# A change to a kernel

A Trainium2 kernel in raw Bass. Each change is traced through the code before it is run; then its result is given, and at the end why.

## The inputs

From the reference program:

~~~python
D_MODEL = 1024
BATCH = 1
SEQ = 256
DEPTH = 2
GRID_W = 64
CTX_LEN = 256
NORM_EPS = 1e-6
ROPE_THETA = 10000.0
Q_BLOCK = 128
GDN_HEADS = 8
GDN_DK = 64
GDN_DV = 64
GDN_CONV = 5
GDN_CHUNK = 64
GDN_QK_W = GDN_HEADS * GDN_DK
GDN_V_W = GDN_HEADS * GDN_DV
MLA_HEADS = 8
MLA_NOPE = 64
MLA_ROPE = 32
MLA_V = 64
MLA_Q_LORA = 256
MLA_KV_LORA = 128
NA_HEADS = 8
NA_DIM = 64
NA_WIN_H = 8
NA_WIN_W = 16
NA_W = NA_HEADS * NA_DIM
GQA_HEADS = 8
GQA_KV_HEADS = 2
GQA_DIM = 64
D_FF = -(-(8 * D_MODEL) // (3 * 256)) * 256
EVEN_SPLITS = (2 * GDN_QK_W + GDN_V_W, GDN_V_W, 2 * GDN_HEADS, 2 * GDN_HEADS, MLA_Q_LORA, MLA_KV_LORA, MLA_ROPE)
ODD_SPLITS = (NA_W, NA_W, NA_W, GQA_HEADS * GQA_DIM, GQA_KV_HEADS * GQA_DIM, GQA_KV_HEADS * GQA_DIM)
IN_EVEN = sum(EVEN_SPLITS)
IN_ODD = sum(ODD_SPLITS)
MIX_EVEN = GDN_V_W + MLA_HEADS * MLA_V
MIX_ODD = NA_W + GQA_HEADS * GQA_DIM
N_EVEN = (DEPTH + 1) // 2
N_ODD = DEPTH // 2
HEAD_DIM = 64
ATTN_WIDTH = D_MODEL // 2
KV_HEADS = 2
def setup_inputs(seed=0):
    out = dict(first_inputs(seed))
    for name, value in second_inputs(seed + 1).items():
        if name != "x":
            out[name + "_2"] = value
    return out
def setup_inputs(seed=0):
    import zlib
    import numpy as np
    out = dict(_drawn_inputs(seed))
    spreads = {}
    factors = {'mla_q_norm': 4.703,
     'mla_kv_norm': 2.98,
     'na_rpb': 12.351,
     'gqa_q_norm': 4.458,
     'gqa_k_norm': 4.477,
     'conv_ln_b_2': 4.665,
     'gdn_out_norm': 2.921}
    for name, (base, spread) in spreads.items():
        noise = np.random.default_rng([zlib.crc32(name.encode()), seed]).standard_normal(out[name].shape)
        drawn = base * np.exp(spread * noise) if base else spread * noise
        out[name] = jnp.asarray(drawn.astype(out[name].dtype))
    for name, factor in factors.items():
        out[name] = (out[name] * factor).astype(out[name].dtype)
    return out
~~~

## The kernel

This version passes the check below. Parts that the changes do not touch are left out, as marked.

~~~python
from contextlib import ExitStack
import concourse.bass as bass
from concourse import mybir
import numpy as np
F32 = mybir.dt.float32
I32 = mybir.dt.int32
ALU = mybir.AluOpType
ACT = mybir.ActivationFunctionType
AX = mybir.AxisListType.X
P = 128
D = 1024
KT = D // P
S = 256
T2 = 2 * S
GRID = 64
# ... lines 16 to 20 left out
HEADS = 8
# ... lines 22 to 27 left out
def columns(width, start=0):
    return [list(range(start + P * i, start + P * (i + 1))) for i in range(width // P)]
EVEN_ODD = [0, 2, 4, 6, 1, 3, 5, 7]
def even_in_columns():
    ab = [[2048 + 8 * i + h for i in range(4) for h in EVEN_ODD] + [-1] * 32 + list(range(2464, 2496)) + [-1] * 32]
    return columns(2048) + ab + columns(256, 2080) + columns(128, 2336)
# ... lines 34 to 36 left out
def pack_tiles(w, tiles, rows=None):
    rows = np.arange(w.shape[0]) if rows is None else rows
    out = []
    for t in tiles:
        t = np.array(t)
        b = np.zeros((len(rows), P), np.float32)
        b[:, t >= 0] = w[rows][:, t[t >= 0]]
        out.append(b.reshape(-1, P, P))
    return np.concatenate(out)
def pack_rows(w, tiles):
    b = pack_tiles(w, tiles)
# ... lines 48 to 51 left out
def weight_blocks(x):
    out = []
    mods = [pack_rows(x["w_mod"][i], columns(512, 512 * n)) for i in range(2) for n in range(12)]
    out += mods[:4]
    out.append(pack_tiles(x["w_in_even"][0], even_in_columns()))
    out += mods[4:]
    kv = x["mla_w_kv_up"][0]
    out.append(pack_tiles(x["mla_w_q_up"][0], [list(range(96 * h, 96 * h + 96)) + [-1] * 32 for h in range(HEADS)]))
    out.append(pack_tiles(kv, [[128 * h + i for h in (2 * j, 2 * j + 1) for i in range(64)] for j in range(4)]))
    out.append(pack_tiles(kv, [[128 * h + 64 + i for h in (2 * j, 2 * j + 1) for i in range(64)] for j in range(4)]))
    out.append(pack_tiles(x["w_out_even"][0], columns(D)))
    for i in range(2):
        if i == 1:
            w = x["w_in_odd"][0]
            out.append(pack_tiles(w, columns(512)))
            out.append(pack_tiles(w, paired(1536)))
            out.append(pack_tiles(w, columns(512, 512)))
            out.append(pack_tiles(w, columns(128, 2048)))
            out.append(pack_rows(w, columns(512, 1024)))
            out.append(pack_rows(w, columns(128, 2176)))
            rows = np.concatenate([np.arange(512)] + [np.array(t) for t in paired(512)])
            out.append(pack_tiles(x["w_out_odd"][0], columns(D), rows))
        out.append(interleaved(pack_tiles(x["w_ffn_gate"][i], columns(FF)), pack_tiles(x["w_ffn_up"][i], columns(FF)), KT))
        out.append(pack_tiles(x["w_ffn_down"][i], columns(D)))
# ... lines 76 to 87 stand in the diff
        pool = np.zeros((256, 256), np.float32)
        for g in range(4):
            pool[64 * g:64 * g + 64, 64 * g:64 * g + 64] = x["pool_w_2"][i, g]
        out.append(np.stack([pool[:P, :P], pool[P:, P:]]))
        rows = np.concatenate([np.array(t) for t in paired(0)] + [np.arange(512, 1024)])
        out.append(pack_tiles(x["w_out_2"][i], columns(D), rows))
        out.append(pack_tiles(x["w_up_2"][i], columns(FF2)))
        out.append(pack_tiles(x["w_down_2"][i], columns(D)))
        out.append(pack_tiles(x["ple_gate_2"][i], columns(D)))
        out.append(pack_tiles(x["ple_proj_2"][i], columns(D)))
# ... lines 98 to 112 left out
def constant_parts():
# ... lines 114 to 118 left out
    c["mirror"] = same & (i % CHUNK == CHUNK - 1 - j % CHUNK)
# ... lines 120 to 123 left out
    for d in range(2):
        for lv in range(6):
            b = 1 << lv
            lo, hi = (i, j) if d == 0 else (j, i)
            levels.append((i // (2 * b) == j // (2 * b)) & (lo % (2 * b) < b) & (hi % (2 * b) >= b))
# ... lines 129 to 147 left out
    col, kc = GRID - 1 - (q % GRID), np.arange(GRID)[None, :]
    start = np.clip(col - 8, 0, GRID - 16)
# ... lines 150 to 152 left out
    c["half_pi"] = np.full((P, 1), np.pi / 2)
    c["eps"] = np.full((P, 1), EPS)
    c["ln_eps"] = np.full((P, 1), LN_EPS)
# ... lines 156 to 162 left out
VECTOR_SIZES = {
    "cond": 16, "b_mod": 96, "g_pre_mix": 16, "g_post_mix": 16, "g_pre_ffn": 16, "g_post_ffn": 16,
    "gdn_conv": 60, "gdn_out_norm": 1, "mla_q_norm": 2, "mla_kv_norm": 1, "gqa_q_norm": 1, "gqa_k_norm": 1,
    "norm_mix_pre": 16, "conv_dw": 2 * 2 * CONV, "conv_b": 4, "conv_ln_g": 4, "conv_ln_b": 4, "pool_scale": 4,
    "norm_mix_post": 16, "norm_mlp_pre": 16, "norm_mlp_post": 16,
}
def vector_parts(x):
# ... lines 170 to 183 left out
    for n in ("norm_mix_pre", "conv_b", "conv_ln_g", "conv_ln_b", "pool_scale", "norm_mix_post", "norm_mlp_pre", "norm_mlp_post"):
        v[n] = cols(x[n + "_2"])
    return v
class Counter:
    def __init__(self, sem):
        self.sem, self.n = sem, 0
    def reserve(self, k):
        b = self.n
        self.n += k
        return b
def need(eng, deps):
    for sig, count in deps:
        if count > 0:
            eng.wait_ge(sig.sem, count)
class Plan:
    ENGINES = ("sync", "gpsimd", "scalar", "vector", "tensor")
    def __init__(self, nc, ctx, const_at, vector_at, n_blocks):
# ... lines 201 to 205 left out
        self.const = self.sbuf("constants", sum(n for _, n in const_at.values()))
        self.vec = self.sbuf("vector_params", sum(n for _, n in vector_at.values()))
        self.ring = self.sbuf("weight_ring", RING * CB * P).rearrange("p (r n) -> p r n", r=RING)
        self.psum = ctx.enter_context(nc.psum_tensor("banks", [P, 8, 512], F32))
        self.chunk_arrived = [self.counter(f"chunk_arrived_{i}") for i in range(RING)]
# ... lines 211 to 213 left out
        self.steps = {"vector": self.counter("vector_order"), "scalar": self.counter("scalar_order")}
    def sbuf(self, name, n, dt=F32):
        return self.ctx.enter_context(self.nc.sbuf_tensor(name, [P, n], dt))[:, :]
    def counter(self, name):
        if name not in self.counters:
            self.counters[name] = Counter(self.ctx.enter_context(self.nc.semaphore(name)))
        return self.counters[name]
# ... lines 221 to 228 left out
    def next_blocks(self, n, done):
# ... lines 230 to 241 left out
    def add(self, **programs):
        self.programs.append(programs)
# ... lines 244 to 251 left out
def matmul_stage(K, n_m, n_k, rhs, T, evac, deps, who=None, k_ready=None, rows=None, name="product", banks=(0, 1, 2, 3)):
    who = who or (lambda m: "scalar")
    made, out = K.counter("products"), {e: K.counter(f"taken_out_by_{e}") for e in ("scalar", "vector")}
    b = made.reserve(n_m)
    after = []
    for m in range(n_m):
        e = out[who(m)]
        after.append((e, e.reserve(1) + 1))
    first = [K.next_blocks(n_k, (made, b + m + 1)) for m in range(n_m)]
    nb = len(banks)
    def tensor(pe):
        need(pe, deps)
        for m in range(n_m):
            if m >= nb:
                need(pe, [after[m - nb]])
            lo, hi = rows(m) if rows else (0, P)
            for k in range(n_k):
                if m == 0 and k_ready:
                    need(pe, k_ready(k))
                K.arrived(pe, first[m] + k)
                mm = pe.matmul(K.psum[lo:hi, banks[m % nb], 0:T], K.block(first[m] + k)[:, lo:hi], rhs(k), start=(k == 0), stop=(k == n_k - 1))
            mm.then_inc(made.sem, 1)
    def taker(mine):
        def program(eng):
            for m in range(n_m):
                if who(m) == mine:
                    lo, hi = rows(m) if rows else (0, P)
                    eng.wait_ge(made.sem, b + m + 1)
                    evac(eng, m, K.psum[lo:hi, banks[m % nb], 0:T]).then_inc(out[mine].sem, 1)
        return program
    K.add(tensor=tensor, scalar=taker("scalar"), vector=taker("vector"))
    last = {}
    for sig, count in after:
        last[sig.sem.name if hasattr(sig.sem, "name") else id(sig)] = (sig, count)
    return list(last.values())
def token_stage(K, n_k, width, lhs, n_t, evac, deps, banks=(0, 1, 2, 3)):
    made, out = K.counter("products"), K.counter("taken_out_by_scalar")
    b, e = made.reserve(1), out.reserve(n_t)
    n = -(-width // P)
    first = K.next_blocks(n_k * n, (made, b + 1))
    def tensor(pe):
        need(pe, deps)
        for k in range(n_k):
            K.arrived(pe, first + k * n)
            for t in range(n_t):
                mm = pe.matmul(K.bank(banks[t], width), lhs(k, t), K.block(first + k * n, n)[:, 0:width], start=(k == 0), stop=(k == n_k - 1))
        mm.then_inc(made.sem, 1)
    def scalar(act):
        act.wait_ge(made.sem, b + 1)
        for t in range(n_t):
            evac(act, t, K.bank(banks[t], width)).then_inc(out.sem, 1)
    K.add(tensor=tensor, scalar=scalar)
    return [(out, e + n_t)]
def scale_stage(K, groups, T, lhs, scale, apply, deps, eps="eps", n_apply=None, src_ready=None):
# ... lines 306 to 309 left out
    def scalar(act):
        need(act, deps)
        i = 0
        for g, tiles in enumerate(groups):
            for t, src in enumerate(tiles):
# ... lines 315 to 318 left out
                act.activation(K.square[:, i % K.n_square, 0:T], src, ACT.Square).then_inc(squared.sem, 1)
# ... lines 320 to 323 left out
            act.activation(K.root[:, g % 2, 0:T], K.bank(4 + g % 2, T), ACT.Sqrt, bias=K.c(eps), scale=scale).then_inc(rooted.sem, 1)
# ... lines 325 to 340 left out
    K.add(scalar=scalar, tensor=tensor, vector=vector)
# ... lines 342 to 362 left out
    K.add(scalar=scalar)
# ... lines 364 to 377 left out
class Modulation:
    def __init__(self, K, layer, n, silu, mod, product_bank, turned_bank):
        self.K, self.layer, self.n, self.silu, self.mod = K, layer, n, silu, mod
# ... lines 381 to 393 left out
    def keep(self, act):
# ... lines 395 to 397 left out
        act.activation(self.row, self.K.bank(self.banks[0]), ACT.Copy).then_inc(self.sig[1].sem, 1)
# ... lines 399 to 403 left out
    def add(self, dve):
        need(dve, self.after(2))
        bias = self.K.v("b_mod").rearrange("p (l m) -> p l m", l=2)[:, self.layer, 4 * self.n:4 * self.n + 4]
        two = self.K.bank(self.banks[1]).rearrange("p (j c x) -> p j c x", j=4, c=2)[:, :, :, 0]
        dve.tensor_tensor(out=self.mod[:, self.layer, 4 * self.n:4 * self.n + 4, :], in0=two, in1=bc(bias, 2, 2), op=ALU.add).then_inc(self.sig[3].sem, 1)
# ... lines 409 to 426 left out
    K.add(tensor=tensor, scalar=scalar, vector=vector)
# ... lines 428 to 434 left out
    K.add(vector=vector)
    return [(sig, b + 1)]
def attention_stage(K, units, length, n_q, scale, q, k, values, bias, out, deps, buf, place="ident"):
# ... lines 438 to 443 left out
    def tensor(pe):
        need(pe, deps)
        def score(i):
# ... lines 447 to 449 left out
            ps = K.bank(i % 2, length)
# ... lines 451 to 477 left out
    def scalar(act):
        for i in range(n + 1):
            if i < n:
# ... lines 481 to 483 left out
                act.activation(prob[:, i % 2, 0:length], K.bank(i % 2, length), ACT.Exp, bias=small[:, 2 + i % 2:3 + i % 2], scale=scale).then_inc(probed.sem, 1)
            if i >= 1:
# ... lines 486 to 490 left out
                act.activation(probT[:, u % 2, 0:nk, t * P:t * P + P], K.bank(2 + j % 2, length).rearrange("p (k n) -> p k n", k=nk), ACT.Copy).then_inc(turned_out.sem, 1)
    def vector(dve):
        step = K.in_turn(dve, "vector")
        def normalise(u):
            dve.wait_ge(weighed.sem, we + u + 1)
            p = 64 * (u % 2)
            ps = K.bank(4 + u % 2, n_q * P)
            step(dve.reciprocal(rec[p:p + 64, 0:n_q * P], ps[64 - p:128 - p, :]))
            dve.tensor_tensor(out=out(u), in0=ps[p:p + 64, :], in1=rec[p:p + 64, 0:n_q * P], op=ALU.mult).then_inc(normed.sem, 1)
        for i in range(n + 4):
            if i < n:
# ... lines 502 to 505 left out
                dve.tensor_scalar(small[:, 2 + i % 2:3 + i % 2], small[:, i % 2:i % 2 + 1], -scale, None, ALU.mult).then_inc(maxed.sem, 1)
            if i >= 4 and (i - 4) % n_q == n_q - 1:
                normalise((i - 4) // n_q)
    K.add(tensor=tensor, scalar=scalar, vector=vector)
    return [(normed, no + units)]
def rope_stage(K, items, rot, T, deps, tmp):
    turned, done = K.counter("rotated"), K.counter("roped")
    n = len(items)
    b, e = turned.reserve(n), done.reserve(n)
    def tensor(pe):
        need(pe, deps)
        for i, (x, lo, hi, *_) in enumerate(items):
            if i >= 2:
                pe.wait_ge(done.sem, e + i - 1)
            pe.matmul(K.psum[lo:hi, 4 + i % 2, 0:T], rot[lo:hi, lo:hi], x, start=True, stop=True).then_inc(turned.sem, 1)
    def vector(dve):
        step = K.in_turn(dve, "vector")
        need(dve, deps)
        for i, (x, lo, hi, cos, sin, out) in enumerate(items):
# ... lines 525 to 528 left out
            ins.then_inc(done.sem, 1)
            if i < n - 1:
                dve.wait_ge(done.sem, e + i + 1)
    K.add(tensor=tensor, vector=vector)
    return [(done, e + n)]
def feed_forward(K, u, T, n_f, hidden, tmp, y, deps, k_ready):
    made, gated, mixed = K.counter("pairs"), K.counter("gated"), K.counter("hidden")
# ... lines 536 to 539 left out
    def tensor(pe):
        need(pe, deps)
        for i in range(2 * n_f):
            if i >= 4:
                pe.wait_ge(mixed.sem, h + i // 2 - 1)
# ... lines 545 to 550 left out
    def scalar(act):
        for f in range(n_f):
            act.wait_ge(made.sem, b + 2 * f + 1)
            if f >= 2:
                act.wait_ge(mixed.sem, h + f - 1)
            act.activation(tmp[:, f % 2, 0:T], K.bank(2 * f % 4, T), ACT.Silu).then_inc(gated.sem, 1)
    def vector(dve):
        for f in range(n_f):
            dve.wait_ge(gated.sem, g + f + 1)
            dve.wait_ge(made.sem, b + 2 * f + 2)
            dve.tensor_tensor(out=hidden[:, f, 0:T], in0=K.bank((2 * f + 1) % 4, T), in1=tmp[:, f % 2, 0:T], op=ALU.mult).then_inc(mixed.sem, 1)
    K.add(tensor=tensor, scalar=scalar, vector=vector)
# ... lines 563 to 582 left out
def gate_stage(K, u, rows2, kpe, G, deps, k_ready):
    made, out, at_act, at_dve, done = (K.counter(n) for n in ("gate_products", "gate_out", "gate_scalar", "gate_vector", "gates_ready"))
# ... lines 585 to 607 left out
    def vector(dve):
# ... lines 609 to 620 left out
        ins.then_inc(done.sem, 1)
    def scalar(act):
        step = K.in_turn(act, "scalar")
        act.wait_ge(made.sem, b + 2)
        act.activation(kpe[64:96, :], K.psum[64:96, 0, :], ACT.Copy).then_inc(out.sem, 1)
        act.activation(ea, rows2[:, 0:16], ACT.Exp).then_inc(at_act.sem, 1)
        act.wait_ge(at_dve.sem, sv + 1)
        act.activation(beta, ab[:, :, 16:32], ACT.Sigmoid).then_inc(at_act.sem, 1)
        step(act.activation(mag, x, ACT.Abs))
        act.activation(ex, mag, ACT.Exp, scale=-1.0).then_inc(at_act.sem, 1)
# ... lines 631 to 637 left out
    K.add(tensor=tensor, vector=vector, scalar=scalar)
    return [(out, o + 1), (done, rd + 1), (at_act, sa + 5)]
def turn_stage(K, src, dst, deps):
# ... lines 641 to 650 left out
    def scalar(act):
        for t in range(4):
            act.wait_ge(turned.sem, b + t + 1)
            act.activation(dst[:, t, :], K.bank(6 + t % 2), ACT.Copy).then_inc(out.sem, 1)
    K.add(tensor=tensor, scalar=scalar)
    return [(out, e + 4)]
def delta_unit(K, B, G, d, t, fill, adds, deps):
# ... lines 658 to 662 left out
    kb, kbe, kd, vb, kbT, QK, U, W, QD, new = (B[n] for n in ("kb", "kbe", "kd", "vb", "kbT", "QK", "U", "W", "QD", "new"))
# ... lines 664 to 759 left out
    def scalar(act):
# ... lines 761 to 767 left out
        act.activation(kbT.rearrange("p i n -> p (i n)"), K.bank(2), ACT.Copy).then_inc(sg["d_kbT_out"].sem, 1)
        if fill[2]:
            fill[2].keep(act)
        for lv in range(1, 6):
            for gr in range(2):
                hit(act, "d_prod", 2 * lv + gr + 1)
                act.activation(A[:, 4 * gr:4 * gr + 4, :], four(gr), ACT.Copy).then_inc(sg["d_prod_out"].sem, 1)
        hit(act, "d_uw")
        act.activation(U, K.bank(0), ACT.Copy)
        act.activation(W.rearrange("p i n -> p (i n)"), K.bank(1), ACT.Copy).then_inc(sg["d_uw_out"].sem, 1)
        if fill[3]:
            fill[3].keep(act)
    def vector(dve):
# ... lines 781 to 786 left out
        dve.tensor_tensor(out=nat(kb), in0=nat(ktok[:, t, :]), in1=coef(G["beta"][:, t, hh]), op=ALU.mult).then_inc(sg["d_kb"].sem, 1)
# ... lines 788 to 808 left out
        def mask(lv, gr):
# ... lines 810 to 850 left out
    K.add(tensor=tensor, scalar=scalar, vector=vector)
    return [(sg["d_o_out"], at["d_o_out"] + 1), (sg["d_uw_out"], at["d_uw_out"] + 1)]
def even_mixer(K, R, u, deps, k_ready, mod_pieces):
# ... lines 854 to 859 left out
    conv = [conv_area.get(2, S) for _ in range(2)]
# ... lines 861 to 883 left out
    def scalar(act):
        act.wait_ge(clear.sem, cb + 1)
        for m in range(17):
            if m < 12:
# ... lines 888 to 890 left out
                act.activation(pads[m % 2][:, :, 2:2 + S], K.bank(m % 4).rearrange("p (s n) -> p s n", s=2), ACT.Copy).then_inc(padded.sem, 1)
            if 1 <= m <= 12:
                act.wait_ge(convolved.sem, cv + m)
                act.activation(qkvT[:, m - 1, :].rearrange("p (s n) -> p s n", s=2), conv[(m - 1) % 2], ACT.Silu).then_inc(silued.sem, 1)
# ... lines 895 to 897 left out
    def vector(dve):
        step = K.in_turn(dve, "vector")
        for m in range(12):
# ... lines 901 to 903 left out
            x, o = pads[m % 2], conv[m % 2]
# ... lines 905 to 910 left out
    K.add(tensor=tensor, scalar=scalar, vector=vector, gpsimd=gpsimd)
    ready_qkv, ready_gate = [(silued, si + 12)], [(go, gb + 4)]
    ready_g = gate_stage(K, u, R.rows, kpe, G, ready_gate, lambda k: [])
    lora = matmul_stage(K, 3, KT, lambda k: u[:, k, :], T,
                        lambda e, m, ps: e.activation((qd[:, m, :] if m < 2 else kvd[:, 0, :]), ps, ACT.Copy), ready_g)
# ... lines 916 to 922 left out
    ga = Area(R.u, R.y, R.arena[:, 10240:], R.m[:, 2048:])
    B = {"mats": [ga.get(8, P) for _ in range(5)], "ktok": ga.get(4, 512), "vtok": ga.get(4, 512)}
    for n in ("kb", "kbe", "kd", "vb", "U", "new"):
        B[n] = ga.get(512)
    B["kbT"], B["W"], B["QD"] = ga.get(4, P), ga.get(4, P), ga.get(4, P)
    B["QK"] = ga.get(8, P)
# ... lines 929 to 935 left out
    zero = K.counter("states_cleared")
    z = zero.reserve(1)
# ... lines 938 to 942 left out
    K.add(gpsimd=clear_states)
# ... lines 944 to 966 left out
    ma = Area(R.u, R.y, R.arena)
    q, k = ma.get(8, T), ma.get(8, T)
    ma = Area(R.arena[:, 10240:], R.arena[:, 0:8192])
    values = ma.get(4, 8, P)
    buf = attention_buffers(K, ma)
    tmp = ma.get(2, T)
    filled, fb = K.counter("ones_filled"), None
    fb = filled.reserve(1)
    K.add(gpsimd=lambda pool: (need(pool, rk), pool.memset(values, 1.0).then_inc(filled.sem, 1)))
    mq = matmul_stage(K, HEADS, 2, lambda kk: qd[:, kk, :], T, lambda e, m, ps: e.activation(q[0:96, m, :], ps, ACT.Copy), rk + rq, rows=lambda m: (0, 96))
    def nope(e, m, ps):
        e.activation(k[0:64, 2 * m, :], ps[0:64, :], ACT.Copy)
        return e.activation(k[0:64, 2 * m + 1, :], ps[64:128, :], ACT.Copy)
    mk = matmul_stage(K, 4, 1, lambda kk: kvd[:, 0, :], T, nope, mq)
    def value(e, t, ps):
        v = ps.rearrange("p (i q n) -> p i q n", i=4, q=2)
        o = values[:, t].rearrange("p (i q) n -> p i q n", q=2)
        e.activation(o[:, :, 0, 0:64], v[:, :, 0, :], ACT.Copy)
        return e.activation(o[:, :, 1, 64:128], v[:, :, 1, :], ACT.Copy)
    mv = token_stage(K, 1, 512, lambda kk, t: kvd[:, 0, t * P:t * P + P], 4, value, mk + [(filled, fb + 1)])
    lat = slice(S, T2)
    items = [(q[0:96, h, lat], 0, 96, K.c("mla_cos")[0:96], K.c("mla_sin")[0:96], q[0:96, h, lat]) for h in range(HEADS)]
    items.append((kpe[64:96, lat], 64, 96, K.c("mla_cos")[64:96], K.c("mla_sin")[64:96], kpe[64:96, lat]))
    rr = rope_stage(K, items, K.c("rot_mla"), S, mv, tmp)
    spread, sb = K.counter("rotary_key_spread"), None
    sb = spread.reserve(1)
    K.add(vector=lambda dve: (need(dve, rr), dve.tensor_copy(k[64:96], bc(kpe[64:96, :], 1, 8)).then_inc(spread.sem, 1)))
    ready = rr + [(spread, sb + 1)] + mv + mk
    for c0, length in ((S, T2), (0, S)):
        ready = attention_stage(K, HEADS, length, 2, 96 ** -0.5,
                                lambda h, t, c0=c0: q[0:96, h, c0 + t * P:c0 + t * P + P], lambda h, n=length: k[0:96, h, 0:n],
                                lambda h, kt: values[:, kt, h, :], None,
                                lambda h, c0=c0: R.mix[64 * (h % 2):64 * (h % 2) + 64, 4 + h // 2, c0:c0 + S], ready, buf)
# ... lines 1000 to 1002 left out
def odd_mixer(K, R, u, deps, k_ready, table_ready):
    area = Area(R.arena, R.y)
    nq, gq, nk, gk = area.get(4, S), area.get(4, S), area.get(4, T2), area.get(1, T2)
    nv, gv = area.get(4, 8, P), area.get(4, 2, P)
    buf = attention_buffers(K, area)
    tmp = area.get(2, T2)
    lat = slice(S, T2)
    filled = K.counter("ones_filled")
    fb = filled.reserve(1)
    def fill(pool):
        need(pool, deps)
        pool.memset(nv, 1.0)
        pool.memset(gv, 1.0).then_inc(filled.sem, 1)
    K.add(gpsimd=fill)
    r = matmul_stage(K, 8, KT, lambda k: u[:, k, lat], S,
                     lambda e, m, ps: e.activation(nq[:, m, :] if m < 4 else gq[:, m - 4, :], ps, ACT.Copy), deps, k_ready=k_ready)
    r = matmul_stage(K, 5, KT, lambda k: u[:, k, :], T2,
                     lambda e, m, ps: e.activation(nk[:, m, :] if m < 4 else gk[:, 0, :], ps, ACT.Copy), r)
    def value(e, t, ps):
        v = ps.rearrange("p (i q n) -> p i q n", i=4, q=2)
        o = nv[:, t].rearrange("p (i q) n -> p i q n", q=2)
        e.activation(o[:, :, 0, 0:64], v[:, :, 0, :], ACT.Copy)
        return e.activation(o[:, :, 1, 64:128], v[:, :, 1, :], ACT.Copy)
    def group_value(e, t, ps):
        e.activation(gv[:, t, 0, 0:64], ps[:, 0:64], ACT.Copy)
        return e.activation(gv[:, t, 1, 64:128], ps[:, 64:128], ACT.Copy)
    tokens = lambda k, t: u[:, k, t * P:t * P + P]
    r = token_stage(K, KT, 512, tokens, 4, value, r + [(filled, fb + 1)])
    r = token_stage(K, KT, P, tokens, 4, group_value, r)
    def head_norm(x, gain):
        def apply(dve, g, rs, emit):
            emit(dve.scalar_tensor_tensor(out=x(g), in0=x(g), scalar=K.v(gain), in1=rs, op0=ALU.mult, op1=ALU.mult))
        return apply
    _, _, r = scale_stage(K, [[gq[:, g, :]] for g in range(4)], S, K.c("halves"), 1.0 / 64, head_norm(lambda g: gq[:, g, :], "gqa_q_norm"), r)
    _, _, r = scale_stage(K, [[gk[:, 0, :]]], T2, K.c("halves"), 1.0 / 64, head_norm(lambda g: gk[:, 0, :], "gqa_k_norm"), r)
    items = [(x, 0, P, K.c("gqa_cos"), K.c("gqa_sin"), x) for x in [gq[:, g, :] for g in range(4)] + [gk[:, 0, lat]]]
    r = rope_stage(K, items, K.c("rot_gqa"), S, r, tmp)
    table = R.table
# ... lines 1041 to 1069 stand in the diff
    ab, sb = a.reserve(1), b.reserve(1)
    ang, turns, quarter = R.angle, R.turns, R.quarter
    two_pi = 2 * np.pi
    c1 = 6.28125
    c2 = float(np.float32(np.round((two_pi - c1) * 2 ** 22) / 2 ** 22))
    c3 = float(np.float32(two_pi - c1 - c2))
    def vector(dve):
        need(dve, deps)
        step = K.in_turn(dve, "vector")
        step(dve.tensor_copy(ang, R.positions))
        step(dve.tensor_scalar(ang, ang, K.c("dsa_freq"), None, ALU.mult))
        step(dve.tensor_scalar(turns, ang, 1.0 / two_pi, 12582912.0, ALU.mult, ALU.add))
        step(dve.tensor_scalar(turns, turns, 12582912.0, None, ALU.subtract))
        for part in (c1, c2, c3):
            step(dve.scalar_tensor_tensor(out=ang, in0=turns, scalar=-part, in1=ang, op0=ALU.mult, op1=ALU.add))
        dve.tensor_scalar(ang, ang, 3.1415925, -3.1415925, ALU.min, ALU.max).then_inc(a.sem, 1)
    def scalar(act):
        act.wait_ge(a.sem, ab + 1)
        K.in_turn(act, "scalar")(act.activation(quarter, ang, ACT.Abs))
        act.activation(R.dsa_sin, ang, ACT.Sin)
        act.activation(R.dsa_cos, quarter, ACT.Sin, bias=K.c("half_pi"), scale=-1.0).then_inc(b.sem, 1)
    K.add(vector=vector, scalar=scalar)
    return [(b, sb + 1)]
def sparse_mixer(K, R, layer, u, deps, k_ready):
    area = Area(R.arena, R.y)
    q, kk, qi, ki = area.get(4, S), area.get(1, S), area.get(8, S), area.get(1, S)
    ga, gs = area.get(2, S), area.get(2, S)
    cpad = area.get(2, CONV - 1 + S)
    ppad = area.get(2, 16 + S)
    values, wi = area.get(2, 2, P), area.get(2, 16)
    buf = attention_buffers(K, area)
    tmp = area.get(2, S)
    mask = area.get(2, S)
    relu = area.get(2, S)
    work, top = area.get(S), area.get(8)
    acc, xc = area.get(2, S), area.get(2, S)
    sums = [area.get(2, 16 + S) for _ in range(4)]
    z = area.get(2, S)
    cleared = K.counter("pads_cleared")
    cb = cleared.reserve(1)
    def clear(pool):
        need(pool, deps)
        pool.memset(cpad[:, :, 0:CONV - 1], 0.0)
        pool.memset(ppad[:, :, 0:16], 0.0)
        for x in sums:
            pool.memset(x[:, :, 0:16], 0.0)
# ... lines 1116 to 1143 stand in the diff
            ins = dve.tensor_scalar(acc[:, m, :], cpad[:, m, 0:S], dw[:, layer, m, 0:1], col("conv_b", m), ALU.mult, ALU.add)
        step(ins)
        for j in range(1, CONV):
            for m in range(2):
                ins = dve.scalar_tensor_tensor(out=acc[:, m, :], in0=cpad[:, m, j:j + S], scalar=dw[:, layer, m, j:j + 1], in1=acc[:, m, :], op0=ALU.mult, op1=ALU.add)
            if j < CONV - 1:
                step(ins)
        ins.then_inc(conv.sem, 1)
        prev = ppad
        for n, s in enumerate(sums):
            w = 1 << n
            lo = 2 * w - 1
            step(dve.tensor_tensor(out=s[:, :, lo:], in0=prev[:, :, lo:], in1=prev[:, :, lo - w:16 + S - w], op=ALU.add))
            prev = s
        count = K.c("pool_count").rearrange("p (m n) -> p m n", m=2)
        for n, s in enumerate(sums):
            rows, m = slice(64 * (n % 2), 64 * (n % 2) + 64), n // 2
            ins = dve.tensor_tensor(out=z[rows, m, :], in0=s[rows, m, 16:], in1=count[rows, m, :], op=ALU.mult)
        step(ins)
        dve.tensor_tensor(out=z, in0=z, in1=ppad[:, :, 16:], op=ALU.subtract).then_inc(conv.sem, 1)
    K.add(vector=convolve)
    mean, centred = K.counter("channel_means"), K.counter("centred")
# ... lines 1166 to 1172 stand in the diff
    def centre(dve):
        dve.wait_ge(mean.sem, mb + 1)
        for m in range(2):
# ... lines 1176 to 1181 stand in the diff
        emit(ins)
    _, _, rc = scale_stage(K, [[xc[:, 0, :], xc[:, 1, :]]], S, K.c("ones"), 1.0 / 256, scaled, [(centred, xb + 1)], eps="ln_eps")
    act_done = K.counter("conv_activated")
    ad = act_done.reserve(1)
    def activate(act, after=rc):
        need(act, after)
        for m in range(2):
            ins = act.activation(xc[:, m, :], xc[:, m, :], ACT.Silu, bias=col("conv_ln_b", m), scale=col("conv_ln_g", m))
# ... lines 1190 to 1198 stand in the diff
    db, rb, ab, kb = dots.reserve(32), relued.reserve(32), added.reserve(32), masked.reserve(1)
    causal = K.c("causal").rearrange("p (t n) -> p t n", t=2)
    def dot_products(pe):
        need(pe, rr)
        for i in range(32):
            t, h = divmod(i, 16)
            p = 64 * (h % 2)
            if i >= 2:
                pe.wait_ge(relued.sem, rb + i - 1)
            pe.matmul(K.bank(i % 2, S), qi[p:p + 64, h // 2, t * P:t * P + P], ki[p:p + 64, 0, :], start=True, stop=True).then_inc(dots.sem, 1)
    def relus(act):
        for i in range(32):
            act.wait_ge(dots.sem, db + i + 1)
            if i >= 2:
                act.wait_ge(added.sem, ab + i - 1)
            act.activation(relu[:, i % 2, :], K.bank(i % 2, S), ACT.Relu).then_inc(relued.sem, 1)
    def select(dve):
        need(dve, rr)
        step = K.in_turn(dve, "vector")
        for t in range(2):
            for h in range(16):
                i = 16 * t + h
                dve.wait_ge(relued.sem, rb + i + 1)
                if h:
                    dve.wait_ge(added.sem, ab + i)
                    ins = dve.scalar_tensor_tensor(out=work, in0=relu[:, i % 2, :], scalar=wi[:, t, h:h + 1], in1=work, op0=ALU.mult, op1=ALU.add)
                else:
                    ins = dve.tensor_scalar(work, relu[:, i % 2, :], wi[:, t, h:h + 1], None, ALU.mult)
                ins.then_inc(added.sem, 1)
            dve.wait_ge(added.sem, ab + 16 * t + 16)
            step(dve.tensor_tensor(out=work, in0=work, in1=causal[:, t, :], op=ALU.add))
            for _ in range(TOPK // 8):
                step(dve.max(top, work))
                step(dve.match_replace(work, top, work, TAKEN))
            step(dve.tensor_scalar(mask[:, t, :], work, TAKEN / 2, NEG, ALU.is_gt, ALU.mult))
# ... lines 1234 to 1243 stand in the diff
def program(nc, weights, const, vectors, x, p_in, rows, rpb, positions, out, const_at, vector_at, n_blocks):
    with ExitStack() as ctx:
        K = Plan(nc, ctx, const_at, vector_at, n_blocks)
        R = Regions()
        h = K.sbuf("residual", KT * T2).rearrange("p (k n) -> p k n", k=KT)
        R.u, R.y, R.m = K.sbuf("normed", KT * T2), K.sbuf("branch", KT * T2), K.sbuf("mix", KT * T2)
        u, y, R.mix = (a.rearrange("p (k n) -> p k n", k=KT) for a in (R.u, R.y, R.m))
        R.arena = K.sbuf("arena", 10820 + 4096)
        K.n_square = 2
        K.square = K.sbuf("squares", 2 * T2).rearrange("p (i n) -> p i n", i=2)
        K.root = K.sbuf("roots", 2 * T2).rearrange("p (i n) -> p i n", i=2)
        K.inverse = K.sbuf("inverses", 2 * T2).rearrange("p (i n) -> p i n", i=2)
        K.small = K.sbuf("attention_small", 4)
# ... lines 1257 to 1259 left out
        R.rows = K.sbuf("decay_rows", 32)
        R.positions = K.sbuf("position_row", S, I32)
        gate = K.sbuf("gates", 64 * 11 + 16 + 128 + 64)
        ga = Area(gate)
        R.gate = {n: ga.get(4, 16) for n in ("x", "mag", "ex", "lg", "g", "beta")}
        R.gate["ea"] = ga.get(16)
        R.gate |= {n: ga.get(2, 4, 8) for n in ("gc", "egc", "ekd", "diff")}
        R.gate |= {"gl_raw": ga.get(2, 4, 16), "gl": ga.get(2, 8, 4)}
        loaded = K.counter("inputs_loaded")
        silued = K.counter("condition")
        lb = loaded.reserve(16 * 6)
        def load(act):
            for dst, src in ((K.const, const), (K.vec, vectors), (h.rearrange("p k n -> p (k n)"), x), (R.rows, rows.to_broadcast([P, 32])), (R.positions, positions.to_broadcast([P, S]))):
                act.dma_start(dst, src).then_inc(loaded.sem, 16)
        have = [(loaded, 16 * 5)]
        sb = silued.reserve(1)
# ... lines 1276 to 1281 left out
        K.add(scalar=load)
        K.add(scalar=condition)
        K.silu_ready = [(silued, sb + 1)]
        def gain_products(layer, slots):
            def todo(dve, step):
                for s in slots:
                    name, part = (("g_pre_mix", 1), ("g_post_mix", 2), ("g_pre_ffn", 4), ("g_post_ffn", 5))[s]
                    m = mod[:, layer, 8 * part:8 * part + 8, :]
                    g = bc(K.v(name)[:, 8 * layer:8 * layer + 8], 2, 2)
                    if s % 2 == 0:
                        step(dve.tensor_scalar(gains[:, layer, s], m, 1.0, None, ALU.add))
                        ins = dve.tensor_tensor(out=gains[:, layer, s], in0=gains[:, layer, s], in1=g, op=ALU.mult)
                    else:
                        ins = dve.tensor_tensor(out=gains[:, layer, s], in0=m, in1=g, op=ALU.mult)
                return ins
            return todo
        def gain(layer, s):
            return lambda k, hf: gains[:, layer, s, k, hf:hf + 1]
        def shift(layer, part):
            return lambda k, hf: mod[:, layer, 8 * part + k, hf:hf + 1]
        r = modulation_stage(K, [Modulation(K, 0, n, silu, mod, 4 + n % 2, 6 + n % 2) for n in range(4)])
        r = gain_stage(K, r + have, gain_products(0, (0,)))
        kr, r = modulated_norm(K, h, T2, 0, gain(0, 0), shift(0, 0), u, r)
        pieces = [lambda a, b, i=i, n=n: Modulation(K, i, n, silu, mod, a, b) for i, n in [(0, n) for n in range(4, 12)] + [(1, n) for n in range(12)]]
        r = even_mixer(K, R, u, r[:0], kr, pieces)
        rest = gain_stage(K, r, gain_products(0, (1, 2, 3)))
        rest = gain_stage(K, rest, gain_products(1, (0, 1, 2, 3)))
        r = r + rest
        r = matmul_stage(K, KT, KT, lambda k: R.mix[:, k, :], T2, lambda e, m, ps: e.activation(y[:, m, :], ps, ACT.Copy), r)
        r = residual(K, h, T2, 0, y, gain(0, 1), r)
# ... lines 1312 to 1333 stand in the diff
        r0 = r
        def load_p(act):
# ... lines 1336 to 1342 stand in the diff
        for layer in range(2):
            def plain(name, layer=layer):
                return lambda k, hf: K.v(name)[:, 8 * layer + k:8 * layer + k + 1]
            kr, _ = modulated_norm(K, h, S, S, plain("norm_mix_pre"), None, u2, r)
            r = sparse_mixer(K, R, layer, u2, r, kr)
            r = matmul_stage(K, KT, KT, lambda k: R.mix2[:, k, :], S, lambda e, m, ps: e.activation(y2[:, m, :], ps, ACT.Copy), r)
            r = residual(K, h, S, S, y2, plain("norm_mix_post"), r)
            kr, _ = modulated_norm(K, h, S, S, plain("norm_mlp_pre"), None, u2, r)
            hidden = R.arena[:, 0:FF2 // P * S].rearrange("p (k n) -> p k n", n=S)
            sqd = K.counter("hidden_squared")
            made = K.counter("taken_out_by_scalar")
            base = made.n
            r = matmul_stage(K, FF2 // P, KT, lambda k: u2[:, k, :], S, lambda e, m, ps: e.activation(hidden[:, m, :], ps, ACT.Relu), [], k_ready=kr)
            qb = sqd.reserve(FF2 // P)
# ... lines 1357 to 1361 left out
            r = matmul_stage(K, KT, FF2 // P, lambda k, hidden=hidden: hidden[:, k, :], S, lambda e, m, ps: e.activation(y2[:, m, :], ps, ACT.Copy), r,
                             k_ready=lambda k, qb=qb: [(sqd, qb + k + 1)])
            r = residual(K, h, S, S, y2, plain("norm_mlp_post"), r)
            r = matmul_stage(K, KT, KT, lambda k: lat[:, k, :], S, lambda e, m, ps: e.activation(y2[:, m, :], ps, ACT.Sigmoid), r)
            def embed(dve, m, ps):
                K.in_turn(dve, "vector")(dve.tensor_tensor(out=y2[:, m, :], in0=y2[:, m, :], in1=ps, op=ALU.mult))
                return dve.tensor_tensor(out=lat[:, m, :], in0=lat[:, m, :], in1=y2[:, m, :], op=ALU.add)
            r = matmul_stage(K, KT, 2, lambda k, layer=layer: pT[:, layer, k, :], S, embed, r + [(p_ready, pb + 16)], who=lambda m: "vector")
        stored = K.counter("stored")
        final = r
        def store(sp):
            need(sp, final)
            sp.dma_start(out, lat).then_inc(stored.sem, 16)
# ... lines 1375 to 1404 left out
def kernel(**inputs):
# ... lines 1406 to 1415 left out
    const = np.concatenate(list(parts.values()), 1)
# ... lines 1417 to 1419 left out
    tokens = np.concatenate([x["ctx"][0], x["x"][0]])
    xT = np.ascontiguousarray(tokens.T.reshape(KT, P, T2).transpose(1, 0, 2)).reshape(P, KT * T2)
    pT = np.ascontiguousarray(x["p_2"][:, 0].reshape(2, S, 2, P).transpose(3, 0, 2, 1))
    rows = np.concatenate([x["gdn_a_log"][0][:, EVEN_ODD].reshape(1, 16), x["gdn_dt_bias"][0][:, EVEN_ODD].reshape(1, 16)], 1)
    arrays = {"weights": weights, "const": const, "vectors": vectors, "tokens": xT, "ple": pT, "rows": np.ascontiguousarray(rows),
              "rpb": np.ascontiguousarray(x["na_rpb"][0]), "positions": np.ascontiguousarray(x["positions_2"])}
# ... lines 1426 to 1432 left out
~~~

## The check

Each version is built for the chip and then run in the instruction-level simulator with its race detector on. The run must end, and the outputs must be finite and agree with the reference within bounds. A version can fail by a data race, a semaphore race, a deadlock, NaN or inf, wrong values, a read of memory that it has not written, or a refusal by the build. The simulator fills memory that was never written with NaN and refuses most reads of bytes that still belong to an earlier tile. The race detector takes semaphore waits and drains, with what follows from them, as order. Queue order serves between TensorE's matmuls and transposes, except in the row-tile case below; on another engine it does not order a compute instruction's write after an earlier compute instruction's read, whatever the distance. It also counts as data races, when nothing orders them, two engines on one PSUM bank and 32-partition quadrant, reads included; two matmuls from different row tiles of one tiling mode into one bank and quadrant; and two Pool instructions in which different Q7 cores both read or both write the same 16 partitions, the cores being counted from each operand's start partition. A wait on an engine's compute instruction covers its earlier compute instructions. Most reads of SBUF or PSUM bytes last written under another tensor's name are refused, padding included.

## Change 1, to the kernel above

~~~diff
--- before.py
+++ after.py
@@ -76,12 +76,12 @@
     for i in range(2):
         w = x["w_in_2"][i]
         o = [0, 512, 640, 768, 1792, 1856, 1872, 2384]
+        out.append(pack_tiles(w, columns(512, o[6])))
+        out.append(pack_tiles(w, columns(256, o[7])))
         out.append(pack_tiles(w, paired(0)))
         out.append(pack_tiles(w, columns(128, o[1])))
         out.append(pack_tiles(w, columns(1024, o[3])))
         out.append(pack_tiles(w, [list(range(o[4], o[4] + 64)) * 2]))
-        out.append(pack_tiles(w, columns(512, o[6])))
-        out.append(pack_tiles(w, columns(256, o[7])))
         out.append(pack_rows(w, columns(128, o[2])))
         out.append(pack_rows(w, [list(range(o[5], o[5] + 16)) + [-1] * 112]))
         out.append(pack_tiles(x["conv_pw_2"][i], columns(256)))
@@ -1041,29 +1041,32 @@
     r = attention_stage(K, HEADS, T2, 2, 64 ** -0.5,
                         lambda h, t: nq[64 * (h % 2):64 * (h % 2) + 64, h // 2, t * P:t * P + P],
                         lambda h: nk[64 * (h % 2):64 * (h % 2) + 64, h // 2, :], lambda h, kt: nv[:, kt, h, :],
-                        lambda h, t: table[:, h, t, :], lambda h: R.mix[64 * (h % 2):64 * (h % 2) + 64, h // 2, lat], r + table_ready, buf, "mirror")
+                        lambda h, t: table[:, h, t, :], lambda h: R.mixed[64 * (h % 2):64 * (h % 2) + 64, h // 2, :], r + table_ready, buf, "mirror")
     return attention_stage(K, HEADS, T2, 2, 64 ** -0.5,
                            lambda h, t: gq[64 * (h % 2):64 * (h % 2) + 64, h // 2, t * P:t * P + P],
                            lambda h: gk[64 * (h % 2):64 * (h % 2) + 64, 0, :], lambda h, kt: gv[:, kt, h % 2, :],
-                           None, lambda h: R.mix[64 * (h % 2):64 * (h % 2) + 64, 4 + h // 2, lat], r, buf)
-def bias_table(K, R, rpb, deps):
-    loaded, done = K.counter("bias_loaded"), K.counter("bias_ready")
-    n = 4
-    lb, db = loaded.reserve(16 * n * 8), done.reserve(1)
-    table = R.table
+                           None, lambda h: R.mixed[64 * (h % 2):64 * (h % 2) + 64, 4 + h // 2, :], r, buf)
+def bias_load(K, R, rpb, deps):
+    loaded = K.counter("bias_loaded")
+    lb = loaded.reserve(16 * 4 * HEADS)
     def gpsimd(pool):
         need(pool, deps)
         for r in range(4):
             for h in range(HEADS):
                 src = bass.AP(rpb.tensor, rpb.offset + (h * 15 + 7 - r) * 31 + 15 - 63, [[1, 64], [31, 4], [1, 64]])
-                pool.dma_start(table[64 * (r % 2):64 * (r % 2) + 64, h, r // 2, :].rearrange("p (a b) -> p a b", a=4), src).then_inc(loaded.sem, 16)
+                pool.dma_start(R.table[64 * (r % 2):64 * (r % 2) + 64, h, r // 2, :].rearrange("p (a b) -> p a b", a=4), src).then_inc(loaded.sem, 16)
+    K.add(gpsimd=gpsimd)
+    return [(loaded, lb + 16 * 4 * HEADS)]
+def bias_window(K, R, deps):
+    done = K.counter("bias_ready")
+    db = done.reserve(1)
     def vector(dve):
-        dve.wait_ge(loaded.sem, lb + 16 * n * 8)
+        need(dve, deps)
         step = K.in_turn(dve, "vector")
-        flat = table.rearrange("p h t (r c) -> p (h t r) c", c=64)
+        flat = R.table.rearrange("p h t (r c) -> p (h t r) c", c=64)
         step(dve.scalar_tensor_tensor(out=flat, in0=flat, scalar=8.0, in1=bc(K.c("window"), 1, 64), op0=ALU.mult, op1=ALU.mult))
         dve.tensor_tensor(out=flat, in0=flat, in1=bc(K.c("outside"), 1, 64), op=ALU.add).then_inc(done.sem, 1)
-    K.add(gpsimd=gpsimd, vector=vector)
+    K.add(vector=vector)
     return [(done, db + 1)]
 def position_tables(K, R, deps):
     a, b = K.counter("angles"), K.counter("sines")
@@ -1116,28 +1119,25 @@
         pool.memset(values, 1.0).then_inc(cleared.sem, 1)
     K.add(gpsimd=clear)
     def take(e, m, ps):
-        if m < 14:
-            o = q[:, m, :] if m < 4 else kk[:, 0, :] if m < 5 else qi[:, m - 5, :] if m < 13 else ki[:, 0, :]
-            return e.activation(o, ps, ACT.Copy)
-        if m < 16:
-            return e.activation(ga[:, m - 14, :], ps, ACT.Copy)
-        if m < 18:
-            return e.activation(gs[:, m - 16, :], ps, ACT.Sigmoid)
-        return e.activation(ppad[:, m - 18, 16:], ps, ACT.Copy)
+        if m < 2:
+            return e.activation(ga[:, m, :], ps, ACT.Copy)
+        if m < 4:
+            return e.activation(gs[:, m - 2, :], ps, ACT.Sigmoid)
+        if m < 6:
+            return e.activation(ppad[:, m - 4, 16:], ps, ACT.Copy)
+        m -= 6
+        o = q[:, m, :] if m < 4 else kk[:, 0, :] if m < 5 else qi[:, m - 5, :] if m < 13 else ki[:, 0, :]
+        return e.activation(o, ps, ACT.Copy)
+    out = K.counter("taken_out_by_scalar")
+    r_conv = [(out, out.n + 6)]
     r = matmul_stage(K, 20, KT, lambda k: u[:, k, 0:S], S, take, deps + [(cleared, cb + 1)], k_ready=k_ready)
-    tokens = lambda k, t: u[:, k, t * P:t * P + P]
-    def value(e, t, ps):
-        e.activation(values[:, t, 0, 0:64], ps[:, 0:64], ACT.Copy)
-        return e.activation(values[:, t, 1, 64:128], ps[:, 64:128], ACT.Copy)
-    r = token_stage(K, KT, P, tokens, 2, value, r)
-    r = token_stage(K, KT, 16, tokens, 2, lambda e, t, ps: e.activation(wi[:, t, :], ps, ACT.Copy, scale=1.0 / 32), r)
     conv, cd = K.counter("conv_steps"), None
     cd = conv.reserve(2)
     dw = K.v("conv_dw").rearrange("p (l m j) -> p l m j", l=2, m=2)
     def col(name, m, n=2):
         return K.v(name)[:, layer * n + m:layer * n + m + 1]
     def convolve(dve):
-        need(dve, r)
+        need(dve, r_conv)
         step = K.in_turn(dve, "vector")
         step(dve.tensor_tensor(out=cpad[:, :, CONV - 1:], in0=ga, in1=gs, op=ALU.mult))
         for m in range(2):
@@ -1166,7 +1166,6 @@
     mb, xb = mean.reserve(1), centred.reserve(1)
     def mean_product(pe):
         pe.wait_ge(conv.sem, cd + 1)
-        need(pe, r)
         for m in range(2):
             mm = pe.matmul(K.bank(6, S), K.c("ones"), acc[:, m, :], start=(m == 0), stop=(m == 1))
         mm.then_inc(mean.sem, 1)
@@ -1176,6 +1175,12 @@
             ins = dve.scalar_tensor_tensor(out=xc[:, m, :], in0=K.bank(6, S), scalar=-1.0 / 256, in1=acc[:, m, :], op0=ALU.mult, op1=ALU.add)
         ins.then_inc(centred.sem, 1)
     K.add(tensor=mean_product, vector=centre)
+    tokens = lambda k, t: u[:, k, t * P:t * P + P]
+    def value(e, t, ps):
+        e.activation(values[:, t, 0, 0:64], ps[:, 0:64], ACT.Copy)
+        return e.activation(values[:, t, 1, 64:128], ps[:, 64:128], ACT.Copy)
+    r = token_stage(K, KT, P, tokens, 2, value, r)
+    r = token_stage(K, KT, 16, tokens, 2, lambda e, t, ps: e.activation(wi[:, t, :], ps, ACT.Copy, scale=1.0 / 32), r)
     def scaled(dve, g, rs, emit):
         for m in range(2):
             ins = dve.tensor_tensor(out=xc[:, m, :], in0=xc[:, m, :], in1=rs, op=ALU.mult)
@@ -1190,9 +1195,6 @@
         ins.then_inc(act_done.sem, 1)
     K.add(scalar=activate)
     mix = R.mix2
-    rc = matmul_stage(K, 2, 2, lambda k: xc[:, k, :], S, lambda e, m, ps: e.activation(mix[:, 4 + m, :], ps, ACT.Copy), [(act_done, ad + 1)] + rc)
-    for g in range(2):
-        rc = matmul_stage(K, 1, 1, lambda k, g=g: z[:, g, :], S, lambda e, m, ps, g=g: e.activation(mix[:, 6 + g, :], ps, ACT.Copy, scale=col("pool_scale", g)), rc + [(conv, cd + 2)])
     items = [(x, 0, P, R.dsa_cos, R.dsa_sin, x) for x in [q[:, i, :] for i in range(4)] + [kk[:, 0, :]] + [qi[:, i, :] for i in range(8)] + [ki[:, 0, :]]]
     rr = rope_stage(K, items, K.c("rot_dsa"), S, r + rc + R.positions_ready, tmp)
     dots, relued, added, masked = (K.counter(n) for n in ("index_dots", "index_relu", "index_added", "index_masked"))
@@ -1234,10 +1236,13 @@
             step(dve.tensor_tensor(out=mask[:, t, :], in0=mask[:, t, :], in1=causal[:, t, :], op=ALU.add)) if t == 0 else \
                 dve.tensor_tensor(out=mask[:, t, :], in0=mask[:, t, :], in1=causal[:, t, :], op=ALU.add).then_inc(masked.sem, 1)
     K.add(tensor=dot_products, scalar=relus, vector=select)
+    rc = matmul_stage(K, 2, 2, lambda k: xc[:, k, :], S, lambda e, m, ps: e.activation(mix[:, 4 + m, :], ps, ACT.Copy), [(act_done, ad + 1), (relued, rb + 32)] + rc)
+    for g in range(2):
+        rc = matmul_stage(K, 1, 1, lambda k, g=g: z[:, g, :], S, lambda e, m, ps, g=g: e.activation(mix[:, 6 + g, :], ps, ACT.Copy, scale=col("pool_scale", g)), rc + [(conv, cd + 2)])
     ra = attention_stage(K, HEADS, S, 2, 64 ** -0.5,
                          lambda h, t: q[64 * (h % 2):64 * (h % 2) + 64, h // 2, t * P:t * P + P],
                          lambda h: kk[64 * (h % 2):64 * (h % 2) + 64, 0, :], lambda h, kt: values[:, kt, h % 2, :],
-                         lambda h, t: mask[:, t, :], lambda h: mix[64 * (h % 2):64 * (h % 2) + 64, h // 2, :], [(masked, kb + 1)] + rr, buf)
+                         lambda h, t: mask[:, t, :], lambda h: mix[64 * (h % 2):64 * (h % 2) + 64, h // 2, :], [(masked, kb + 1)] + rr + rc, buf)
     return ra + rc
 class Regions:
     pass
@@ -1312,22 +1317,28 @@
         for layer in range(2):
             T, lo = (T2, 0) if layer == 0 else (S, S)
             if layer == 1:
-                R.table = R.arena[:, 10820:10820 + 4096].rearrange("p (h t n) -> p h t n", h=HEADS, t=2)
-                table_ready = bias_table(K, R, rpb, r)
                 kr, _ = modulated_norm(K, h, T2, 0, gain(1, 0), shift(1, 0), u, r)
                 full = R.arena
                 R.arena = full[:, 0:10820]
+                R.mixed = full[:, 10820:10820 + KT * S].rearrange("p (k n) -> p k n", k=KT)
                 r = odd_mixer(K, R, u, [], kr, table_ready)
                 R.arena = full
-                r = matmul_stage(K, KT, KT, lambda k: R.mix[:, k, S:T2], S, lambda e, m, ps: e.activation(y[:, m, 0:S], ps, ACT.Copy), r)
+                r = matmul_stage(K, KT, KT, lambda k: R.mixed[:, k, :], S, lambda e, m, ps: e.activation(y[:, m, 0:S], ps, ACT.Copy), r)
                 r = residual(K, h, S, S, y, gain(1, 1), r)
             kr, _ = modulated_norm(K, h, T, lo, gain(layer, 2), shift(layer, 3), u, r)
             fa = Area(R.arena)
             hidden, tmp = fa.get(22, T), fa.get(2, T)
+            if layer == 0:
+                R.table = R.m.rearrange("p (h t n) -> p h t n", h=HEADS, t=2)
+                table_loaded = bias_load(K, R, rpb, r)
+            else:
+                R.angle, R.turns, R.quarter, R.dsa_sin, R.dsa_cos = (R.m[:, 2048 + S * i:2048 + S * i + S] for i in range(5))
+                R.positions_ready = position_tables(K, R, r)
             r = feed_forward(K, u, T, FF // P, hidden, tmp, y, [], kr)
+            if layer == 0:
+                table_ready = bias_window(K, R, table_loaded)
             r = residual(K, h, T, lo, y, gain(layer, 3), r)
         lat = h[:, :, S:T2]
-        R.angle, R.turns, R.quarter, R.dsa_sin, R.dsa_cos = (R.m[:, 2048 + S * i:2048 + S * i + S] for i in range(5))
         pT = R.u[:, KT * S:KT * S + 4 * S].rearrange("p (l k n) -> p l k n", l=2, k=2)
         p_ready = K.counter("ple_loaded")
         pb = p_ready.reserve(16)
@@ -1336,7 +1347,6 @@
             need(act, r0)
             act.dma_start(pT, p_in).then_inc(p_ready.sem, 16)
         K.add(scalar=load_p)
-        R.positions_ready = position_tables(K, R, r)
         u2 = R.u[:, 0:KT * S].rearrange("p (k n) -> p k n", k=KT)
         y2 = R.y[:, 0:KT * S].rearrange("p (k n) -> p k n", k=KT)
         R.mix2 = R.m[:, 0:KT * S].rearrange("p (k n) -> p k n", k=KT)
~~~

### Trace

1. The diff in order.
 - `weight_blocks`: the 512 columns at `o[6]` and 256 at `o[7]` move ahead of the other `w_in_2` tiles.
 - `odd_mixer`: both attention outputs go to `R.mixed` instead of `R.mix[..., lat]`.
 - `bias_table` splits into `bias_load` (Pool DMAs, `bias_loaded`) and `bias_window` (Vector, `bias_ready`).
 - `sparse_mixer`: `take` is renumbered, `convolve` waits on `r_conv`, `mean_product` (bank 6) loses `need(pe, r)`, the token stages move after `centre`, and the `xc`/`z` products move after `select` (banks 0 and 1).
 - `program`: `R.table` moves from the arena tail to `R.m`, its load and window move into layer 0's feed-forward, `R.mixed` takes arena columns 10820 to 12867, and the position tables move ahead of layer 1's feed-forward.

2. Weight order. `matmul_stage(K, 20, KT, ...)` takes tiles in stream order. Tiles 0 to 3 are `columns(512, o[6])`, which `take` sends to `ga` and `gs`. Tiles 4 and 5 go to `ppad`. After `m -= 6`, 0 to 3 is `q`, 4 `kk`, 5 to 12 `qi`, 13 `ki`. The packed order gives 4 + 1 + 8 + 1 = 14 tiles, so the total is 20. The next blocks are `o[2]`, `o[5]`, `conv_pw_2` and pool, and the calls still come in that order. This closes.

3. `r_conv = [(out, out.n + 6)]` is formed before the stage reserves. With base n, tile 5 gives `e.reserve(1) + 1` = n + 6, and only Scalar increments this counter, in tile order. `convolve` therefore starts with `ga`, `gs` and `ppad` written. The cleared pads are covered too: the products wait on `(cleared, cb + 1)`, and the takes wait on the products.

4. Can `mean_product` meet an older reader of bank 6? The printed later reader is the previous layer's `centre` on Vector. `pe.wait_ge(conv.sem, cd + 1)` waits on a later Vector instruction, and a wait covers that engine's earlier ones. Deadlock is also excluded: the 160 products precede it on TensorE, and `convolve` needs only six takes.

5. Late products. Banks 0 and 1 are read by `relus`. The `xc` stage waits on `(relued, rb + 32)`, the last of 32, and on `act_done`. The pool products add `(conv, cd + 2)`. Attention gets `rc`, so it cannot write banks 0 or 1 before their evacuation. `rope_stage` receives scale_stage's `rc`, whose multiply follows the root read from bank 4. Its `q`, `kk`, `qi` and `ki` are covered by `r`, the count after the last token evacuation. `xc`, `z`, `tmp`, `relu` and `work` come from separate `area.get` calls. These places close.

6. `R.table` in `R.m`. The view needs 8 × 2 × 256 = 4096 columns, and `R.m` has KT × T2 = 4096. The Pool DMAs wait on `r`, the residual after layer 0's mixer, which follows the products that read `R.mix`. `lb + 16 * 4 * HEADS` is 512 for 32 DMAs of 16, the full count, as the Trainium skill's DMA page requires before the data can be taken as landed. `bias_window` waits on that, and the attention waits on `table_ready`.

7. `R.mixed`. Columns 10820 to 12867 overlap layer 0's `hidden` (22 × 512 = 11264) and `tmp` (to 12288). The attention's Vector writes come after products gated by `kr`, hence after layer 0's residual. The position tables use `R.m` columns 2048 to 3327, and their `r` follows the odd mixer's last table read. Both close.

8. Waits that left with a removed block. `bias_table` stood in layer 1, and its Pool program opened with `need(pool, deps)`, where `deps` was `r` after layer 0's final residual. The next Pool program is `fill` inside `odd_mixer`, whose own wait is `need(pool, deps)`. The call is `odd_mixer(K, R, u, [], kr, table_ready)`, so that list is empty and `fill` waits for nothing itself. Did the old wait in `bias_table` hold it back? Yes: waits on the Pool queue precede what is issued after them.

9. What holds `fill` now? The last Pool wait before it is the one in `bias_load(K, R, rpb, r)`, issued before `feed_forward` of layer 0, with `r` from the mixer residual. The DMAs are only issued by Pool; nothing makes Pool wait for them. `feed_forward` prints `K.add(tensor=tensor, scalar=scalar, vector=vector)`, and `matmul_stage` and `scale_stage` add no Pool program. `bias_window` is Vector only. The bodies of `residual` and `modulated_norm` are left out. The `K.add` printed between gaps there is `K.add(scalar=scalar)`, and no Pool wait is visible.

10. Do the bytes overlap? In `odd_mixer`, `Area(R.arena, R.y)` yields `nq` 1024, `gq` 1024, `nk` 2048 and `gk` 512 columns, 4608 in all. Taken in order, `nv` (4 × 8 × 128 = 4096) lies at 4608 to 8703 and `gv` (1024) at 8704 to 9727. `R.arena` is then `full[:, 0:10820]`. Layer 0's `hidden` lies at 0 to 11263 in tiles of 512, so `nv` covers the tiles from 9 to 16. `Area` is left out, but any other placement inside 0 to 10819 also lies in `hidden`, and one in `R.y` would meet the branch output `y`.

11. First trips. After the mixer residual, Pool issues 32 DMAs and then runs `pool.memset(nv, 1.0)`. On the other side Vector writes `hidden[:, f, 0:T]` for f = 0 to 21, and TensorE reads those tiles in the down product. For f = 9, Vector writes columns 4608 to 5119 and Pool writes 1.0 there. Vector's wait is on `gated` and `made`; Pool's is on a residual before both. No semaphore runs from one to the other.

12. Could `filled` supply the order? It is incremented after the memsets and awaited only by odd_mixer's first `token_stage`, long after. It orders the memset before `value`, not after layer 0's reads. Could the DMAs take long enough? Duration is not order for the race detector. The absent edge is the same on every schedule.

13. Ranking. The unordered `nv`/`gv` memsets against layer 0's `hidden` come first and are certain. Depending on timing, the same fault could also corrupt `hidden`, or overwrite the ones that attention needs for its row sums, but the unordered write is met before any output comparison. The sparse mixer, table contents and weight order give no competing fault. The expected result is a data race on the arena, because the removed `bias_table` call carried the only visible Pool wait for the end of layer 0.

Verdict before the run: it fails with a data race (chance of passing: 5 in 100).

### Result

The version failed with a data race.

~~~text
RaceCondition: Single-core race (core 0)
WRITE(arena) without proper synchronization with prior op WRITE(arena) which is Pool instruction #42, but this WRITE is only synchronized with Pool instructions through #9.
Prior Instruction I-588 :  PL Memset out=[dt.float32@arena_set+4608:[[14916, 128], [1, 4096]]] mode=Const constant=1065353216 
Current Instruction I-4362 : DVE TensorTensor wait:S[pairs]>=20 out=[dt.float32@arena_set+4608:[[14916, 128], [1, 512]]] in=[dt.float32@banks_set+1536:[[4096, 128], [1, 512]], dt.float32@arena_set+11776:[[14916, 128], [1, 512]]] op=AluOpType.mult  update:S[hidden]++1
~~~

## Trying a fix

Steps 8 to 11 found this. I-588 is `pool.memset(nv, 1.0)`, 4096 columns from arena 4608; I-4362 writes `hidden` tile 9, waiting only on pairs 20. `fill` must get layer 0's final residual; the call can pass that `r`.

~~~diff
--- before.py
+++ after.py
@@ -1322,5 +1322,5 @@
                 R.arena = full[:, 0:10820]
                 R.mixed = full[:, 10820:10820 + KT * S].rearrange("p (k n) -> p k n", k=KT)
-                r = odd_mixer(K, R, u, [], kr, table_ready)
+                r = odd_mixer(K, R, u, r, kr, table_ready)
                 R.arena = full
                 r = matmul_stage(K, KT, KT, lambda k: R.mixed[:, k, :], S, lambda e, m, ps: e.activation(y[:, m, 0:S], ps, ACT.Copy), r)
~~~

At the call `r` is still layer 0's final residual, so both memsets in `fill` follow every use of `hidden` and of the branch in `y`. The first products also wait on `r`, which precedes `kr`, so no cycle arises and no count or space changes. The remaining risk is a second fault, hidden until now, in the left-out bodies or the reordered sparse mixer; the trace's closed steps make that the smaller chance. Chance of passing: 88 in 100.

The patched version passed the check.

The pass confirms that `fill` lacked the wait for layer 0's final residual; the patched version was not run on a chip. The words "waiting only on pairs 20" above hold only for the wait that the message prints: the code also puts `dve.wait_ge(gated.sem, g + f + 1)` before that write, and neither wait orders it against the memset. The patch cures the fault. It gives up the freedom of the two memsets to run beside layer 0's feed-forward, which the kernel before the change did not have either. The first products also get the wait; another place to mend is `fill` alone, with a list of its own.

## Why change 1 failed

The rule is the check's: two accesses of the same bytes by different engines, at least one of them a write, need an order that follows from semaphore waits or drains, and an earlier position in the program supplies none. Before the change, the wait at the head of `bias_table` held the Pool queue and so covered the empty list of `fill`.

A chip would be exposed too: the Trainium skill's architecture overview says that engines run in parallel unless a semaphore stands between them, so the ones can overwrite `hidden`, or `hidden` can overwrite the ones. Not run on a chip.

The trace in hindsight. The forecast was right, and by the real cause. Steps 8 to 11 decided it, and they hold. Step 9 rested partly on the left-out bodies of `residual` and `modulated_norm`, and step 10 on the left-out `Area`; the message settles both for this pair, since it reports the memset as unsynchronized and gives its place. The patched version, which differs only in that argument, passes, so the closings of the weight order, `r_conv`, banks 0, 1 and 6, the table in `R.m` and `R.mixed` are borne out in the simulator only.

To carry over. When a block that opens with a queue's wait is moved or removed, look at the later programs on that same engine: where a program's own dependency list does not cover the last conflicting users of a reused buffer, check which wait now orders its accesses after them.
